# A change to a kernel

A Trainium2 kernel in Tile. Each change is traced through the code before it is run; then its result is given, and at the end why.

## The inputs

From the reference program:

~~~python
D_MODEL = 1024
BATCH = 1
SEQ = 1024
DEPTH = 1
N_MEM = 256
SB_HEADS = 8
SB_HEAD_DIM = 64
SB_WIDTH = SB_HEADS * SB_HEAD_DIM
ML_HEADS = 4
ML_HEAD_DIM = 128
ML_WIDTH = ML_HEADS * ML_HEAD_DIM
ML_CONV = 4
ML_CHUNK = 128
XA_HEADS = 4
XA_HEAD_DIM = 128
XA_WIDTH = XA_HEADS * XA_HEAD_DIM
N_BRANCH = 3
D_FF = 2816
FF_CONV = 3
Q_BLOCK = 128
EPS = 1e-6
IN_SIZES = (SB_WIDTH, SB_WIDTH, SB_WIDTH, ML_WIDTH, ML_WIDTH, ML_WIDTH, ML_WIDTH,
            ML_HEADS, ML_HEADS, XA_WIDTH, N_BRANCH * D_MODEL)
IN_TOTAL = sum(IN_SIZES)
kernel_name = 'stickbreak_mlstm_memxattn_convffn_hybrid'
_drawn_inputs = setup_inputs
def setup_inputs(seed: int = 0) -> dict:
    key = jax.random.key(seed)
    ks = jax.random.split(key, 24)
    def nrm(k, shape, scale):
        return jax.random.normal(k, shape, jnp.float32) * scale
    def gain(k, shape):
        return 1.0 + 0.02 * jax.random.normal(k, shape, jnp.float32)
    return {
        'x': nrm(ks[0], (BATCH, SEQ, D_MODEL), 1.0),
        'mem': nrm(ks[1], (BATCH, N_MEM, D_MODEL), 1.0),
        'g_mix': gain(ks[2], (DEPTH, D_MODEL)),
        'w_in': nrm(ks[3], (DEPTH, D_MODEL, IN_TOTAL), D_MODEL ** -0.5),
        'ml_conv_w': nrm(ks[4], (DEPTH, ML_CONV, 2 * ML_WIDTH), ML_CONV ** -0.5),
        'ml_conv_b': nrm(ks[5], (DEPTH, 2 * ML_WIDTH), 0.01),
        'ml_b_i': nrm(ks[6], (DEPTH, ML_HEADS), 0.1),
        'ml_b_f': jnp.linspace(3.0, 6.0, ML_HEADS, dtype=jnp.float32)[None, :] + nrm(ks[7], (DEPTH, ML_HEADS), 0.1),
        'ml_g_out': gain(ks[8], (DEPTH, ML_HEADS, ML_HEAD_DIM)),
        'g_mem': gain(ks[9], (DEPTH, D_MODEL)),
        'w_mem_kv': nrm(ks[10], (DEPTH, D_MODEL, 2 * XA_WIDTH), D_MODEL ** -0.5),
        'xa_g_q': gain(ks[11], (DEPTH, XA_HEAD_DIM)),
        'xa_g_k': gain(ks[12], (DEPTH, XA_HEAD_DIM)),
        'w_sb_out': nrm(ks[13], (DEPTH, SB_WIDTH, D_MODEL), SB_WIDTH ** -0.5),
        'w_ml_out': nrm(ks[14], (DEPTH, ML_WIDTH, D_MODEL), ML_WIDTH ** -0.5),
        'w_xa_out': nrm(ks[15], (DEPTH, XA_WIDTH, D_MODEL), XA_WIDTH ** -0.5),
        'w_o': nrm(ks[16], (DEPTH, D_MODEL, D_MODEL), D_MODEL ** -0.5),
        'g_ffn': gain(ks[17], (DEPTH, D_MODEL)),
        'w_up': nrm(ks[18], (DEPTH, D_MODEL, 2 * D_FF), D_MODEL ** -0.5),
        'ff_conv_w': nrm(ks[19], (DEPTH, FF_CONV, 2 * D_FF), FF_CONV ** -0.5),
        'ff_conv_b': nrm(ks[20], (DEPTH, 2 * D_FF), 0.01),
        'w_down': nrm(ks[21], (DEPTH, D_FF, D_MODEL), D_FF ** -0.5),
    }
def setup_inputs(seed=0):
    import zlib
    import numpy as np
    out = dict(_drawn_inputs(seed))
    spreads = {}
    factors = {'g_mix': 4.01,
     'ml_conv_b': 64.0,
     'ml_b_i': 200.0,
     'ml_g_out': 96.2,
     'g_mem': 8.0,
     'xa_g_q': 8.0,
     'xa_g_k': 8.0,
     'g_ffn': 13.711,
     'ff_conv_b': 27.327}
    for name, (base, spread) in spreads.items():
        noise = np.random.default_rng([zlib.crc32(name.encode()), seed]).standard_normal(out[name].shape)
        drawn = base * np.exp(spread * noise) if base else spread * noise
        out[name] = __import__('jax').numpy.asarray(drawn.astype(out[name].dtype))
    for name, factor in factors.items():
        out[name] = (out[name] * factor).astype(out[name].dtype)
    return out
~~~

## The kernel

This version passes the check below.

~~~python
import math
from contextlib import ExitStack
import concourse.bass as bass
import concourse.tile as tile
from concourse import mybir
from concourse.masks import make_identity
from concourse._compat import with_exitstack
F32 = mybir.dt.float32
F32R = mybir.dt.float32r
AF = mybir.ActivationFunctionType
ALU = mybir.AluOpType
AX = mybir.AxisListType
PSUM = bass.MemoryType.PSUM
DRAM = bass.MemoryType.DRAM
P = 128
D = 1024
S = 1024
HALF = 512
KT = D // P
NMEM = 256
SBH, SBD = 8, 64
MLH, MLD = 4, 128
XAH, XAD = 4, 128
DFF = 2816
NF = DFF // P
NCH = S // P
EPS = 1e-6
NEG = -1.0
C_GMIX, C_GMEM, C_GFFN, C_CW, C_CB, C_GOUT, C_GQ, C_GK, C_FW, C_FB, C_BI, C_BF, C_END = (
    0, 8, 16, 24, 56, 64, 68, 69, 70, 202, 246, 247, 248)
T_SBQ, T_SBK, T_MLQ, T_MLK, T_MLO, T_XAQ, T_GATE = 0, 4, 8, 12, 16, 20, 24
@with_exitstack
def tile_hybrid_layer(ctx: ExitStack, tc: tile.TileContext, xT, memT, vecs, w_t, w_n, w_kv, w_if,
                      w_br, w_o, w_up, w_dn, outT):
    nc = tc.nc
    const = ctx.enter_context(tc.tile_pool(name="const", bufs=1))
    sb = ctx.enter_context(tc.tile_pool(name="sb", bufs=1))
    ps = ctx.enter_context(tc.tile_pool(name="ps", bufs=2, space=PSUM))
    dr = ctx.enter_context(tc.tile_pool(name="dr", bufs=1, space=DRAM))
    uid = [0]
    def nm(s):
        uid[0] += 1
        return f"{s}_{uid[0]}"
    BUFS = {"h": 16, "pg": 16, "sf": 4, "xk": 1, "xv": 1, "raw": 2, "whi": 2, "wlo": 2, "hf": 8,
            "mw": 8, "sm": 24}
    def T(shape, tag, dt=F32, bufs=None):
        return sb.tile(shape, dt, tag=tag, name=nm(tag), bufs=bufs or BUFS[tag])
    def page(tag="pg", dt=F32):
        return T([P, S], tag, dt)
    def half(dt=F32):
        return T([P, HALF], "hf", dt)
    def small(n, p=P):
        return T([p, n], "sm")
    def bank(tag):
        return ps.tile([P, HALF], F32, tag=tag, name=nm("ps_" + tag), bufs=2)
    def dtile(shape, name):
        return dr.tile(shape, F32, tag=name, name=name)
    def hs(h):
        return slice(h * HALF, (h + 1) * HALF)
    def ts(t):
        return slice(t * P, (t + 1) * P)
    ident = const.tile([P, P], F32, tag="ident", name="ident")
    make_identity(nc, ident)
    ones = const.tile([P, P], F32, tag="ones", name="ones")
    nc.vector.memset(ones, 1.0)
    nhalf = const.tile([P, 8], F32, tag="nhalf", name="nhalf")
    nc.vector.memset(nhalf, -0.5)
    vec = const.tile([P, C_END], F32, tag="vec", name="vec")
    def col(i, n=1):
        return vec[:, i:i + n]
    def split(src, hi, lo, eng=None):
        nc.scalar.activation(hi, src, AF.Copy)
        (eng or nc.vector).tensor_sub(lo, src, hi.bitcast(F32))
    def wsplit(src, tag=None):
        raw = T([P, S], "raw")
        nc.sync.dma_start(raw, src)
        hi = T([P, S], tag or "whi", F32R)
        lo = T([P, S], tag or "wlo", F32R)
        split(raw, hi, lo)
        return hi, lo
    def mm3(out, lh, ll, rh, rl, start, stop):
        nc.tensor.matmul(out, lh, rh, start=start, stop=False)
        nc.tensor.matmul(out, lh, rl, start=False, stop=False)
        nc.tensor.matmul(out, ll, rh, start=False, stop=stop)
    def rstd_cols(ps_cols, n, width):
        c = small(8)[:, :n]
        nc.vector.tensor_scalar(c, ps_cols, 1.0 / width, EPS, op0=ALU.mult, op1=ALU.add)
        r = small(8)[:, :n]
        nc.gpsimd.tensor_tensor(r, c, nhalf[:, :n], op=ALU.pow)
        return r
    def rstd_rows(acc, n):
        nt = n // P
        pc = bank("tr")
        for t in range(nt):
            nc.tensor.matmul(pc[:, t:t + 1], acc[:, ts(t)], ones[:, :1], start=True, stop=True)
        r = rstd_cols(pc[:, :nt], nt, D)
        dg = half()
        for t in range(nt):
            nc.vector.tensor_scalar(dg[:, ts(t)], ident, r[:, t:t + 1], None, op0=ALU.mult)
        pb = bank("tr")
        nc.tensor.matmul(pb[:, :n], ones, dg[:, :n], start=True, stop=True)
        return pb[:, :n]
    def norm_split(src, g, rows, hi, lo):
        n = src.shape[-1]
        t = half()[:, :n]
        nc.vector.scalar_tensor_tensor(t, src, g, rows, op0=ALU.mult, op1=ALU.mult)
        split(t, hi, lo)
    nc.sync.dma_start(vec, vecs)
    mraw = [page() for _ in range(2)]
    for i in range(2):
        nc.sync.dma_start(mraw[i].rearrange("p (k m) -> p k m", k=4),
                          memT[4 * i:4 * i + 4].rearrange("k p m -> p k m"))
    msq = [page() for _ in range(2)]
    for i in range(2):
        nc.scalar.activation(msq[i], mraw[i], AF.Square)
    nc.vector.tensor_add(msq[0], msq[0], msq[1])
    nc.vector.tensor_add(msq[0][:, :512], msq[0][:, :512], msq[0][:, 512:])
    nc.vector.tensor_add(msq[0][:, :256], msq[0][:, :256], msq[0][:, 256:512])
    mrow = rstd_rows(msq[0][:, :NMEM], NMEM)
    mh = [page(dt=F32R) for _ in range(2)]
    ml = [page(dt=F32R) for _ in range(2)]
    for k in range(KT):
        c = slice((k % 4) * NMEM, (k % 4 + 1) * NMEM)
        norm_split(mraw[k // 4][:, c], col(C_GMEM + k), mrow, mh[k // 4][:, c], ml[k // 4][:, c])
    gqk = const.tile([P, 1], F32, tag="gqk", name="gqk")
    nc.vector.tensor_mul(gqk, col(C_GQ), col(C_GK))
    xk = T([P, XAH, NMEM], "xk", bufs=1)
    xv = T([P, 2, XAH * XAD], "xv", bufs=1)
    for which in range(2):
        pm = [bank("pj") for _ in range(2)]
        for b in range(4):
            wh, wl = wsplit(w_kv[which, b])
            for m in range(2):
                for kk in range(2):
                    k = 2 * b + kk
                    c = slice((k % 4) * NMEM + m * P, (k % 4) * NMEM + (m + 1) * P)
                    mm3(pm[m], mh[k // 4][:, c], ml[k // 4][:, c], wh[:, hs(kk)], wl[:, hs(kk)],
                        k == 0, k == KT - 1)
        for m in range(2):
            if which == 1:
                nc.scalar.activation(xv[:, m, :], pm[m], AF.Copy)
                continue
            ss = small(8)
            junk = half()
            for h in range(XAH):
                nc.scalar.activation(junk[:, ts(h)], pm[m][:, ts(h)], AF.Square,
                                     accum_out=ss[:, h:h + 1])
            r = rstd_cols(ss[:, :XAH], XAH, XAD)
            kn = half()
            for h in range(XAH):
                nc.vector.tensor_scalar(kn[:, ts(h)], pm[m][:, ts(h)], r[:, h:h + 1], None, op0=ALU.mult)
            pt = bank("tr")
            for h in range(XAH):
                nc.tensor.transpose(pt[:, ts(h)], kn[:, ts(h)], ident)
            nc.vector.tensor_scalar(xk[:, :, ts(m)], pt.rearrange("p (h m) -> p h m", h=XAH),
                                    gqk, None, op0=ALU.mult)
    hh = [page("h", F32R) for _ in range(KT)]
    hl = [page("h", F32R) for _ in range(KT)]
    for h in (1, 0):
        xr = []
        for i in range(4):
            t = page()
            nc.sync.dma_start(t.rearrange("p (k r) -> p k r", k=2),
                              xT[2 * i:2 * i + 2, :, hs(h)].rearrange("k p r -> p k r"))
            xr.append(t)
        acc = page()
        nc.scalar.activation(acc, xr[0], AF.Square)
        for i in range(1, 4):
            sq = page()
            nc.scalar.activation(sq, xr[i], AF.Square)
            nc.vector.tensor_add(acc, acc, sq)
        nc.vector.tensor_add(acc[:, :HALF], acc[:, :HALF], acc[:, HALF:])
        rows = rstd_rows(acc[:, :HALF], HALF)
        for k in range(KT):
            norm_split(xr[k // 2][:, hs(k % 2)], col(C_GMIX + k), rows, hh[k][:, hs(h)], hl[k][:, hs(h)])
    def proj(src, rh, rl, consume, halves=(1, 0), tag="pj"):
        wh, wl = wsplit(src)
        for h in halves:
            p = bank(tag() if callable(tag) else tag)
            for k in range(KT):
                mm3(p, wh[:, ts(k)], wl[:, ts(k)], rh[k][:, hs(h)], rl[k][:, hs(h)], k == 0, k == KT - 1)
            consume(h, p)
    def proj_in(i, consume):
        proj(w_t[i], hh, hl, consume)
    def proj_nat(which, consume):
        ws = [wsplit(w_n[which, b], "pg") for b in range(4)]
        for t in range(NCH - 1, -1, -1):
            p = bank("pj")
            for k in range(KT):
                wh, wl = ws[k // 2]
                mm3(p, hh[k][:, ts(t)], hl[k][:, ts(t)], wh[:, hs(k % 2)], wl[:, hs(k % 2)],
                    k == 0, k == KT - 1)
            consume(t, p)
    def sb_qk(p):
        qs = [page(dt=F32R) for _ in range(2)]
        ks = [page(dt=F32R) for _ in range(2)]
        kl = page(dt=F32R)
        A, B = slice(0, 64), slice(64, 128)
        def eq(h, b):
            c = hs(h)
            nc.scalar.activation(qs[0][A, c], b[A], AF.Copy)
            nc.scalar.activation(qs[1][B, c], b[B], AF.Copy)
            nc.vector.tensor_sub(qs[0][B, c], b[A], qs[0][A, c].bitcast(F32))
            nc.vector.tensor_sub(qs[1][A, c], b[B], qs[1][B, c].bitcast(F32))
        def ek(h, b):
            c = hs(h)
            nc.scalar.activation(ks[0][A, c], b[A], AF.Copy)
            nc.scalar.activation(ks[1][B, c], b[B], AF.Copy)
            nc.scalar.activation(ks[0][B, c], b[A], AF.Copy)
            nc.scalar.activation(ks[1][A, c], b[B], AF.Copy)
            nc.vector.tensor_sub(kl[A, c], b[A], ks[0][A, c].bitcast(F32))
            nc.vector.tensor_sub(kl[B, c], b[B], ks[1][B, c].bitcast(F32))
        proj_in(T_SBQ + p, eq)
        proj_in(T_SBK + p, ek)
        return qs, ks, kl
    y_d = [dtile([4, P, S], f"y{b}_d") for b in range(3)]
    def store_y(b, j, h, src_ps):
        t = half()
        nc.scalar.activation(t, src_ps, AF.Copy)
        nc.sync.dma_start(y_d[b][j, :, hs(h)], t)
    def sb_attn(p, st):
        qs, ks, kl = st
        pv = None
        for rb in range(NCH - 1, -1, -1):
            n = (NCH - rb) * P
            nb = n // P
            if rb % 4 == 3:
                pv = bank("pv")
            sg, F = [], []
            for a in range(2):
                g, f = page("sf"), page("sf")
                for o in range(0, n, HALF):
                    w = min(HALF, n - o)
                    z = bank("z")
                    c = slice(rb * P + o, rb * P + o + w)
                    nc.tensor.matmul(z[:, :w], qs[a][:, ts(rb)], ks[a][:, c], start=True, stop=False)
                    q = slice(64 * a, 64 * a + 64)
                    nc.tensor.matmul(z[:, :w], qs[a][q, ts(rb)], kl[q, c], start=False, stop=True)
                    nc.scalar.activation(f[:, o:o + w], z[:, :w], AF.Sigmoid, scale=-0.125)
                    nc.scalar.activation(g[:, o:o + w], z[:, :w], AF.Sigmoid, scale=0.125)
                nc.gpsimd.affine_select(out=f[:, :P], in_=f[:, :P], pattern=[[1, P]], compare_op=ALU.is_gt,
                                        fill=1.0, base=0, channel_multiplier=-1)
                nc.gpsimd.affine_select(out=g[:, :P], in_=g[:, :P], pattern=[[1, P]], compare_op=ALU.is_gt,
                                        fill=0.0, base=0, channel_multiplier=-1)
                nc.vector.tensor_tensor_scan(f[:, :n], f[:, :n], f[:, :n], 1.0, op0=ALU.mult, op1=ALU.bypass)
                nc.vector.tensor_mul(g[:, 1:n], g[:, 1:n], f[:, 0:n - 1])
                sg.append(g)
            for o in range(0, nb, 4):
                m = min(4, nb - o)
                wt = []
                for a in range(2):
                    pt = bank("tr")
                    for j in range(m):
                        nc.tensor.transpose(pt[:, ts(j)], sg[a][:, ts(o + j)], ident)
                    t = half()
                    nc.scalar.activation(t[:, :m * P], pt[:, :m * P], AF.Copy)
                    wt.append(t)
                for j in range(m):
                    s = rb + o + j
                    for a in range(2):
                        nc.tensor.matmul(
                            pv[64 * a:64 * a + 64, ts(rb % 4)],
                            sbv[s // 2][:, s % 2, (2 * p + a) * 64:(2 * p + a + 1) * 64],
                            wt[a][:, ts(j)], start=(o + j == 0), stop=(o + j == nb - 1))
            if rb % 4 == 0:
                store_y(0, p, rb // 4, pv)
    st = sb_qk(0)
    sbv = [T([P, 2, HALF], "pg") for _ in range(4)]
    def ev_sbv(t, p):
        nc.scalar.activation(sbv[t // 2][:, t % 2, :], p, AF.Copy)
    proj_nat(0, ev_sbv)
    wraw = T([P, KT, 8], "hf")
    nc.sync.dma_start(wraw, w_if.rearrange("p (k n) -> p k n", n=8))
    wif = T([P, KT, P], "pg", F32R)
    nc.vector.memset(wif.bitcast(F32), 0.0)
    for g in range(2):
        src = wraw[:, :, 4 * g:4 * g + 4]
        hi = wif[:, :, 32 * g:32 * g + 4]
        nc.scalar.activation(hi, src, AF.Copy)
        nc.vector.tensor_sub(wif[:, :, 64 + 32 * g:68 + 32 * g], src, hi.bitcast(F32))
    if_d = dtile([2, MLH, S], "if_d")
    for h in (1, 0):
        p = bank("pj")
        for k in range(KT):
            nc.tensor.matmul(p[:100], wif[:, k, :100], hh[k][:, hs(h)], start=(k == 0), stop=False)
            nc.tensor.matmul(p[:100], wif[:, k, :100], hl[k][:, hs(h)], start=False, stop=(k == KT - 1))
        for g in range(2):
            a, b = half(), half()
            nc.scalar.activation(a[:MLH], p[64 + 32 * g:68 + 32 * g], AF.Copy)
            nc.vector.scalar_tensor_tensor(b[:MLH], p[32 * g:32 * g + 4], vec[:MLH, C_BI + g:C_BI + g + 1],
                                           a[:MLH], op0=ALU.add, op1=ALU.add)
            nc.sync.dma_start(if_d[g, :, hs(h)], b[:MLH])
    R = NCH * MLH
    def rows_tile():
        return T([R, P], "mw")
    gi, gf = rows_tile(), rows_tile()
    for g, t in ((0, gi), (1, gf)):
        nc.sync.dma_start(t, if_d[g].rearrange("h (c t) -> c h t", t=P))
    e = rows_tile()
    nc.scalar.activation(e, gf, AF.Abs)
    nc.scalar.activation(e, e, AF.Exp, scale=-1.0)
    u = rows_tile()
    nc.vector.tensor_scalar(u, e, 1.0, None, op0=ALU.add)
    lu = rows_tile()
    nc.scalar.activation(lu, u, AF.Ln)
    nc.vector.scalar_tensor_tensor(e, u, 1.0, e, op0=ALU.subtract, op1=ALU.subtract)
    nc.vector.reciprocal(u, u)
    nc.vector.tensor_mul(e, e, u)
    nc.vector.tensor_sub(lu, lu, e)
    bcur = rows_tile()
    nc.vector.scalar_tensor_tensor(bcur, gf, 0.0, lu, op0=ALU.min, op1=ALU.subtract)
    def suffix(cur, op):
        s = 1
        while s < P:
            nxt = rows_tile()
            nc.vector.tensor_tensor(nxt[:, :P - s], cur[:, :P - s], cur[:, s:], op=op)
            nc.vector.tensor_copy(nxt[:, P - s:], cur[:, P - s:])
            cur = nxt
            s *= 2
        return cur
    bcum = suffix(bcur, ALU.add)
    ga = T([R, P], "ga", bufs=1)
    nc.vector.tensor_sub(ga, gi, bcum)
    amax = suffix(ga, ALU.max)
    bl_d = dtile([2, R], "bl_d")
    nc.sync.dma_start(bl_d[0].rearrange("(r o) -> r o", o=1), bcum[:, 0:1])
    nc.sync.dma_start(bl_d[1].rearrange("(r o) -> r o", o=1), amax[:, 0:1])
    last = small(16, MLH)
    for g in range(2):
        nc.sync.dma_start(last[:, 8 * g:8 * g + 8].rearrange("h (c o) -> h c o", o=1),
                          bl_d[g].rearrange("(c h o) -> h c o", h=MLH, o=1))
    mp = small(8, MLH)
    nc.vector.memset(mp, 0.0)
    for c in range(NCH - 1, 0, -1):
        nc.vector.tensor_scalar(mp[:, c - 1:c], mp[:, c:c + 1], last[:, 8 + c:9 + c], last[:, c:c + 1],
                                op0=ALU.max, op1=ALU.add)
    mp_d = dtile([NCH, MLH], "mp_d")
    nc.sync.dma_start(mp_d.rearrange("c (h o) -> h c o", o=1), mp.rearrange("h (c o) -> h c o", o=1))
    mprev = small(1, R)
    nc.sync.dma_start(mprev, mp_d.rearrange("c (h o) -> (c h) o", o=1))
    gm = T([R, P], "gm", bufs=1)
    nc.vector.tensor_scalar(gm, amax, mprev, -1.0, op0=ALU.max, op1=ALU.mult)
    ge = rows_tile()
    nc.scalar.activation(ge, gm, AF.Exp, bias=mprev)
    gw = rows_tile()
    nc.scalar.activation(gw, ga, AF.Exp, bias=gm[:, 0:1])
    gfl = rows_tile()
    nc.vector.tensor_sub(gfl, gm, bcum)
    nc.scalar.activation(gfl, gfl, AF.Exp)
    me_d = dtile([2, R, P], "me_d")
    nc.sync.dma_start(me_d[0], gm)
    nc.sync.dma_start(me_d[1], ge)
    pt = bank("tr")
    for i, t in enumerate((ga, gw, gfl)):
        nc.tensor.transpose(pt[:, i * R:(i + 1) * R], t, ident[:R, :R])
    cols = const.tile([P, 3, R], F32, tag="cols", name="cols")
    nc.vector.tensor_copy(cols.rearrange("p a r -> p (a r)"), pt[:, :3 * R])
    for p in range(4):
        sb_attn(p, st)
        if p < 3:
            st = sb_qk(p + 1)
    KAP = (0.5, 0.5 / math.sqrt(MLD))
    cw = const.tile([P, 40], F32, tag="cw", name="cw")
    for g in range(2):
        for a, b, n in ((0, C_CW, 16), (32, C_CB, 4)):
            nc.vector.tensor_scalar(cw[:, a + g * n:a + (g + 1) * n], col(b + g * n, n), KAP[g], None,
                                    op0=ALU.mult)
    def conv(h, p, taps, bias, out, halo):
        n = len(taps)
        nc.scalar.activation(out, p, AF.Identity, bias=bias, scale=taps[0])
        for s in range(1, n):
            nc.vector.scalar_tensor_tensor(out[:, :HALF - s], p[:, s:], taps[s], out[:, :HALF - s],
                                           op0=ALU.mult, op1=ALU.add)
        if h == 1:
            nc.vector.tensor_copy(halo[:, :n - 1], p[:, :n - 1])
        else:
            for s in range(1, n):
                nc.vector.scalar_tensor_tensor(out[:, HALF - s:], halo[:, :s], taps[s], out[:, HALF - s:],
                                               op0=ALU.mult, op1=ALU.add)
    def ml_qk(i):
        out = page()
        g = i // 4
        halo = small(4)
        taps = [cw[:, 4 * i + 3 - s:4 * i + 4 - s] for s in range(4)]
        def ev(h, p):
            y, th = half(), half()
            conv(h, p, taps, cw[:, 32 + i:33 + i], y, halo)
            nc.scalar.activation(th, y, AF.Tanh, scale=0.5 / KAP[g])
            nc.vector.scalar_tensor_tensor(out[:, hs(h)], th, 1.0, y, op0=ALU.add, op1=ALU.mult)
        proj_in(T_MLQ + i, ev)
        return out
    def ml_o(j):
        out = page("sf")
        def ev(h, p):
            c = hs(h)
            nc.scalar.activation(out[:, c], p, AF.Tanh, scale=0.5)
            nc.vector.tensor_scalar(out[:, c], out[:, c], 1.0, 0.5, op0=ALU.add, op1=ALU.mult)
        proj_in(T_MLO + j, ev)
        return out
    def ml_chunk(g, c, q, k, o, state):
        hd = (2 * g, 2 * g + 1)
        me = T([P, 2, 2, P], "hf")
        for i in range(2):
            nc.sync.dma_start(me[:, i].rearrange("p h t -> p (h t)"),
                              me_d[i, 4 * c + 2 * g:4 * c + 2 * g + 2].rearrange("h t -> (h t)")
                              .partition_broadcast(P))
        nc.gpsimd.affine_select(out=me[:, 0], in_=me[:, 0], pattern=[[0, 2], [-1, P]], compare_op=ALU.is_ge,
                                fill=-1e30, base=0, channel_multiplier=1)
        dt_ = T([P, 2, P], "mw")
        qt = T([P, 2, P], "mw")
        for i, h in enumerate(hd):
            r = 4 * c + h
            nc.scalar.activation(dt_[:, i], me[:, 0, i], AF.Exp, bias=cols[:, 0, r:r + 1])
            nc.gpsimd.tensor_mul(qt[:, i], q[i][:, ts(c)], me[:, 1, i])
        pz = bank("z")
        for i in range(2):
            nc.tensor.matmul(pz[:, ts(i)], k[i][:, ts(c)], q[i][:, ts(c)], start=True, stop=True)
        nc.vector.tensor_mul(dt_.rearrange("p h t -> p (h t)"), dt_.rearrange("p h t -> p (h t)"), pz[:, :2 * P])
        vx = vext[c // 2]
        pn = bank("pv")
        first = state[0] is None
        for i, h in enumerate(hd):
            o_ = pn[:, i * 129:(i + 1) * 129]
            if not first:
                nc.tensor.matmul(o_, qt[:, i], state[0][:, i], start=True, stop=False)
            nc.tensor.matmul(o_, dt_[:, i], vx[:, c % 2, h], start=first, stop=True)
        if c > 0:
            kw = T([P, 2, P], "mw")
            pk = bank("tr")
            for i, h in enumerate(hd):
                nc.tensor.transpose(pk[:, ts(i)], k[i][:, ts(c)], ident)
            for i, h in enumerate(hd):
                r = 4 * c + h
                nc.vector.tensor_scalar(kw[:, i], pk[:, ts(i)], cols[:, 1, r:r + 1], None, op0=ALU.mult)
            pst = bank("z")
            for i, h in enumerate(hd):
                nc.tensor.matmul(pst[:, i * 129:(i + 1) * 129], kw[:, i], vx[:, c % 2, h], start=True, stop=True)
            new = T([P, 2, 129], "mst", bufs=2)
            for i in range(2):
                s_ = pst[:, i * 129:(i + 1) * 129]
                if first:
                    nc.vector.tensor_copy(new[:, i], s_)
                else:
                    nc.vector.scalar_tensor_tensor(new[:, i], state[0][:, i], me[:, 1, i, 0:1], s_,
                                                   op0=ALU.mult, op1=ALU.add)
            state[0] = new
        pn2 = pn[:, :258].rearrange("p (h v) -> p h v", h=2)
        rd = small(2)
        r0 = 4 * c + 2 * g
        nc.vector.scalar_tensor_tensor(rd, pn2[:, :, 128], -1.0, cols[:, 2, r0:r0 + 2],
                                       op0=ALU.mult, op1=ALU.max)
        nc.vector.tensor_tensor(rd, rd, pn2[:, :, 128], op=ALU.max)
        nc.vector.reciprocal(rd, rd)
        ss = small(2)
        yn = T([P, 2, P], "mw")
        for i in range(2):
            nc.scalar.activation(yn[:, i], pn2[:, i, :P], AF.Square, scale=rd[:, i:i + 1],
                                 accum_out=ss[:, i:i + 1])
        rr = rstd_cols(ss, 2, MLD)
        for i in range(2):
            nc.vector.tensor_scalar(yn[:, i], pn2[:, i, :P], rd[:, i:i + 1], rr[:, i:i + 1],
                                    op0=ALU.mult, op1=ALU.mult)
        py = bank("tr")
        for i in range(2):
            nc.tensor.transpose(py[:, ts(i)], yn[:, i], ident)
        for i, h in enumerate(hd):
            nc.vector.scalar_tensor_tensor(o[i][:, ts(c)], py[:, ts(i)], col(C_GOUT + h), o[i][:, ts(c)],
                                           op0=ALU.mult, op1=ALU.mult)
    def ml_group_in(g):
        q = [ml_qk(2 * g + i) for i in range(2)]
        k = [ml_qk(4 + 2 * g + i) for i in range(2)]
        return q, k
    def ml_group(g, q, k, o):
        state = [None]
        for c in range(NCH - 1, -1, -1):
            ml_chunk(g, c, q, k, o, state)
        for i in range(2):
            nc.sync.dma_start(y_d[1][2 * g + i], o[i])
    qk = ml_group_in(0)
    vext = [T([P, 2, MLH, 129], "pg") for _ in range(4)]
    for t in vext:
        nc.vector.memset(t[:, :, :, 128:129], 1.0)
    def ev_v(t, p):
        nc.scalar.activation(vext[t // 2][:, t % 2, :, :P], p.rearrange("p (h v) -> p h v", h=MLH), AF.Copy)
    proj_nat(1, ev_v)
    o0 = [ml_o(i) for i in range(2)]
    ml_group(0, *qk, o0)
    qk = ml_group_in(1)
    o1 = [ml_o(2 + i) for i in range(2)]
    def xa_q(h):
        out = page()
        pc = bank("pv")
        def ev(hf, p):
            nc.scalar.activation(out[:, hs(hf)], p, AF.Copy)
            sq = half()
            nc.scalar.activation(sq, p, AF.Square)
            for t in range(4):
                nc.tensor.matmul(pc[:, 4 * hf + t:4 * hf + t + 1], sq[:, ts(t)], ones[:, :1],
                                 start=True, stop=True)
        proj_in(T_XAQ + h, ev)
        r = rstd_cols(pc[:, :8], 8, XAD)
        rs = small(8)
        nc.vector.tensor_scalar(rs, r, 1.0 / math.sqrt(XAD), None, op0=ALU.mult)
        return out, rs
    def xa_attn(h, q, rs):
        for hf in (1, 0):
            pts = [bank("tr") for _ in range(2)]
            for t2 in range(2):
                z = bank("z")
                t0 = 4 * hf + 2 * t2
                for i in range(2):
                    nc.tensor.matmul(z[:, i * NMEM:(i + 1) * NMEM], q[:, ts(t0 + i)], xk[:, h, :],
                                     start=True, stop=True)
                mx, sm = small(2), small(2)
                nc.vector.reduce_max(mx, z.rearrange("p (t m) -> p t m", t=2), axis=AX.X)
                nc.vector.scalar_tensor_tensor(mx, mx, -1.0, rs[:, t0:t0 + 2], op0=ALU.mult, op1=ALU.mult)
                pr = half()
                for i in range(2):
                    c = slice(i * NMEM, (i + 1) * NMEM)
                    nc.scalar.activation(pr[:, c], z[:, c], AF.Exp, bias=mx[:, i:i + 1],
                                         scale=rs[:, t0 + i:t0 + i + 1], accum_out=sm[:, i:i + 1])
                nc.vector.reciprocal(sm, sm)
                for i in range(2):
                    c = slice(i * NMEM, (i + 1) * NMEM)
                    nc.vector.tensor_scalar(pr[:, c], pr[:, c], sm[:, i:i + 1], None, op0=ALU.mult)
                for i in range(2):
                    for m in range(2):
                        nc.tensor.transpose(pts[m][:, ts(2 * t2 + i)],
                                            pr[:, i * NMEM + m * P:i * NMEM + (m + 1) * P], ident)
            pv = bank("pv")
            for m in range(2):
                pT = half()
                nc.scalar.activation(pT, pts[m], AF.Copy)
                nc.tensor.matmul(pv, xv[:, m, ts(h)], pT, start=(m == 0), stop=(m == 1))
            store_y(2, h, hf, pv)
    ml_group(1, *qk, o1)
    for h in range(XAH):
        xa_attn(h, *xa_q(h))
    NG = 12
    gate_d = dtile([NG, P, S], "gate_d")
    def gate(i, store):
        th = {}
        def ev(h, p):
            th[h] = half()
            nc.scalar.activation(th[h], p, AF.Tanh, scale=0.5)
            if store:
                nc.sync.dma_start(gate_d[i, :, hs(h)], th[h])
        proj_in(T_GATE + i, ev)
        return th
    for i in range(NG):
        gate(i, True)
    merged = [page() for _ in range(KT)]
    def get_gate(i):
        if i >= NG:
            return gate(i, False)
        th = {}
        for h in (1, 0):
            th[h] = half()
            nc.sync.dma_start(th[h], gate_d[i, :, hs(h)])
        return th
    ths = {0: get_gate(0)}
    for i in range(3 * KT):
        b, n = i // KT, i % KT
        if i + 1 < 3 * KT:
            ths[i + 1] = get_gate(i + 1)
        if n == 0:
            ys = [wsplit(y_d[b][j], "pg") for j in range(4)]
        if n % 2 == 0:
            wh, wl = wsplit(w_br[b, n // 2])
        th = ths.pop(i)
        for h in (1, 0):
            p = bank("pj")
            for j in range(4):
                c = slice(((n % 2) * 4 + j) * P, ((n % 2) * 4 + j + 1) * P)
                mm3(p, wh[:, c], wl[:, c], ys[j][0][:, hs(h)], ys[j][1][:, hs(h)], j == 0, j == 3)
            dst = merged[n][:, hs(h)]
            if b == 0:
                nc.vector.scalar_tensor_tensor(dst, th[h], 1.0, p, op0=ALU.add, op1=ALU.mult)
            else:
                nc.vector.scalar_tensor_tensor(th[h], th[h], 1.0, p, op0=ALU.add, op1=ALU.mult)
                nc.vector.tensor_add(dst, dst, th[h])
    m_hi = [page("h", F32R) for _ in range(KT)]
    m_lo = [page("h", F32R) for _ in range(KT)]
    for h in (1, 0):
        for n in range(KT):
            split(merged[n][:, hs(h)], m_hi[n][:, hs(h)], m_lo[n][:, hs(h)])
    x1_d = dtile([KT, P, S], "x1_d")
    h2h = [page(dt=F32R) for _ in range(KT)]
    h2l = [page(dt=F32R) for _ in range(KT)]
    for h in (1, 0):
        x1p, x1s = [], []
        acc = half()
        def ev(d):
            def f(h, p):
                xr = half()
                nc.sync.dma_start(xr, xT[d, :, hs(h)])
                if d % 2 == 0:
                    x1p.append(page("sf"))
                x1 = x1p[d // 2][:, hs(d % 2)]
                nc.vector.scalar_tensor_tensor(x1, p, 0.5, xr, op0=ALU.mult, op1=ALU.add)
                nc.sync.dma_start(x1_d[d, :, hs(h)], x1)
                x1s.append(x1)
                if d == 0:
                    nc.scalar.activation(acc, x1, AF.Square)
                else:
                    nc.scalar.activation(xr, x1, AF.Square)
                    nc.vector.tensor_add(acc, acc, xr)
            return f
        for d in range(KT):
            proj(w_o[d], m_hi, m_lo, ev(d), halves=(h,))
        rows = rstd_rows(acc, HALF)
        for k in range(KT):
            norm_split(x1s[k], col(C_GFFN + k), rows, h2h[k][:, hs(h)], h2l[k][:, hs(h)])
    cyc = [0]
    def any_bank():
        cyc[0] += 1
        return ("pj", "z", "tr", "pv")[cyc[0] % 4]
    def ffn_up(f):
        ys = {}
        act = page("h" if f < 16 else ("sf" if f < 20 else ("xk" if f < 21 else "xv")))
        for g in range(2):
            i = g * NF + f
            halo = small(4)
            taps = [col(C_FW + 3 * i + 2 - s) for s in range(3)]
            def ev(h, p):
                y = half()
                conv(h, p, taps, col(C_FB + i), y, halo)
                if g == 0:
                    ys[h] = y
                else:
                    nc.scalar.activation(y, y, AF.Silu)
                    nc.vector.tensor_mul(act[:, hs(h)], y, ys[h])
            proj(w_up[i], h2h, h2l, ev, tag=any_bank)
        return act
    acts = [ffn_up(f) for f in range(NF)]
    for dh in range(2):
        pb = [bank(t) for _ in range(2) for t in ("pj", "z", "tr", "pv")]
        for f2 in range(NF // 2):
            wh, wl = wsplit(w_dn[dh, f2])
            for ff in range(2):
                f = 2 * f2 + ff
                ah, al = page(dt=F32R), page(dt=F32R)
                split(acts[f], ah, al)
                for d in range(4):
                    c = slice(ff * HALF + d * P, ff * HALF + (d + 1) * P)
                    for h in range(2):
                        mm3(pb[2 * d + h], wh[:, c], wl[:, c], ah[:, hs(h)], al[:, hs(h)], f == 0, f == NF - 1)
        for d in range(4):
            for h in range(2):
                dd = 4 * dh + d
                t = half()
                nc.sync.dma_start(t, x1_d[dd, :, hs(h)])
                nc.vector.tensor_add(t, t, pb[2 * d + h])
                nc.sync.dma_start(outT[dd, :, hs(h)], t)
def _lay_out(inp):
    import numpy as np
    f = {k: np.asarray(v) for k, v in inp.items()}
    def tiles(w):
        n = w.shape[1] // P
        return w.reshape(KT, P, n, P).transpose(2, 1, 0, 3).reshape(n, P, KT * P)
    def wide(w):
        return w.reshape(4, 2, P, HALF).transpose(0, 2, 1, 3).reshape(4, P, 2 * HALF)
    def cols(v):
        return v.reshape(-1, P).T
    a = {}
    a["xT"] = f["x"][0][::-1].T.reshape(KT, P, S)
    a["memT"] = f["mem"][0].T.reshape(KT, P, NMEM)
    w = f["w_in"][0]
    o = [0]
    for n in (512, 512, 512, 512, 512, 512, 512, 4, 4, 512, 3072):
        o.append(o[-1] + n)
    sbq, sbk, sbv, mlq, mlk, mlv, mlo, mli, mlf, xaq, gate = (w[:, o[i]:o[i + 1]] for i in range(11))
    a["w_t"] = np.concatenate([tiles(t) for t in (sbq, sbk, mlq, mlk, mlo, xaq, gate)])
    a["w_n"] = np.stack([wide(sbv), wide(mlv)])
    kv = f["w_mem_kv"][0]
    a["w_kv"] = np.stack([wide(kv[:, :512]), wide(kv[:, 512:])])
    a["w_if"] = np.concatenate([mli, mlf], axis=1).reshape(KT, P, 8).transpose(1, 0, 2).reshape(P, KT * 8)
    a["w_br"] = np.stack([
        f[n][0].reshape(4, P, 4, 2, P).transpose(2, 1, 3, 0, 4).reshape(4, P, S)
        for n in ("w_sb_out", "w_ml_out", "w_xa_out")])
    a["w_o"] = tiles(f["w_o"][0])
    a["w_up"] = tiles(f["w_up"][0])
    a["w_dn"] = f["w_down"][0].reshape(NF // 2, 2, P, 2, HALF).transpose(3, 0, 2, 1, 4).reshape(2, NF // 2, P, S)
    z = np.zeros((P, C_END), np.float32)
    z[:, C_GMIX:C_GMIX + 8] = cols(f["g_mix"][0])
    z[:, C_GMEM:C_GMEM + 8] = cols(f["g_mem"][0])
    z[:, C_GFFN:C_GFFN + 8] = cols(f["g_ffn"][0])
    z[:, C_CW:C_CW + 32] = f["ml_conv_w"][0].T.reshape(8, P, 4).transpose(1, 0, 2).reshape(P, 32)
    z[:, C_CB:C_CB + 8] = cols(f["ml_conv_b"][0])
    z[:, C_GOUT:C_GOUT + 4] = f["ml_g_out"][0].T
    z[:, C_GQ] = f["xa_g_q"][0]
    z[:, C_GK] = f["xa_g_k"][0]
    z[:, C_FW:C_FW + 132] = f["ff_conv_w"][0].T.reshape(44, P, 3).transpose(1, 0, 2).reshape(P, 132)
    z[:, C_FB:C_FB + 44] = cols(f["ff_conv_b"][0])
    z[:MLH, C_BI] = f["ml_b_i"][0]
    z[:MLH, C_BF] = f["ml_b_f"][0]
    a["vecs"] = z
    return {k: np.ascontiguousarray(v) for k, v in a.items()}
_ARGS = ("xT", "memT", "vecs", "w_t", "w_n", "w_kv", "w_if", "w_br", "w_o", "w_up", "w_dn")
def kernel(**inputs):
    import numpy as np
    import concourse.bacc as bacc
    from concourse.bass_utils import run_bass_kernel_spmd
    nc = bacc.Bacc("TRN2", target_bir_lowering=False, num_devices=1)
    laid = _lay_out(inputs)
    arrays, args = {}, []
    for name in _ARGS:
        v = laid[name]
        arrays[f"in_{name}_dram"] = v
        args.append(nc.dram_tensor(f"in_{name}_dram", v.shape, mybir.dt.from_np(v.dtype), kind="ExternalInput").ap())
    args.append(nc.dram_tensor("out_0_dram", (KT, P, S), F32, kind="ExternalOutput").ap())
    with tile.TileContext(nc) as tc:
        tile_hybrid_layer(tc, *args)
    r = run_bass_kernel_spmd(nc, [arrays], core_ids=[0])
    o = r.results[0]["out_0_dram"].reshape(D, S)
    return np.ascontiguousarray(o.T[::-1])[None]
~~~

## The check

Each version is built for the chip and then run in the instruction-level simulator with its race detector on. The run must end, and the outputs must be finite and agree with the reference within bounds. A version can fail by a data race, a semaphore race, a deadlock, NaN or inf, wrong values, a read of memory that it has not written, or a refusal by the build. The simulator fills memory that was never written with NaN and refuses most reads of bytes that still belong to an earlier tile. Tile gives a tile its slot at its first write; tiles of one tag take their slots in the order in which the code first writes them, while other ready work may be reordered; a deadlock over slots is found when the kernel is built. The race detector takes semaphore waits and drains, with what follows from them, as order. Queue order serves between TensorE's matmuls and transposes, except in the row-tile case below; on another engine it does not order a compute instruction's write after an earlier compute instruction's read, whatever the distance. It also counts as data races, when nothing orders them, two engines on one PSUM bank and 32-partition quadrant, reads included; two matmuls from different row tiles of one tiling mode into one bank and quadrant; and two Pool instructions in which different Q7 cores both read or both write the same 16 partitions, the cores being counted from each operand's start partition. A wait on an engine's compute instruction covers its earlier compute instructions. Most reads of SBUF or PSUM bytes last written under another tensor's name are refused, padding included.

## Change 1, to the kernel above

~~~diff
--- before.py
+++ after.py
@@ -25,6 +25,7 @@
 NF = DFF // P
 NCH = S // P
 EPS = 1e-6
+NG = 12
 NEG = -1.0
 C_GMIX, C_GMEM, C_GFFN, C_CW, C_CB, C_GOUT, C_GQ, C_GK, C_FW, C_FB, C_BI, C_BF, C_END = (
     0, 8, 16, 24, 56, 64, 68, 69, 70, 202, 246, 247, 248)
@@ -41,14 +42,16 @@
     def nm(s):
         uid[0] += 1
         return f"{s}_{uid[0]}"
-    BUFS = {"h": 16, "pg": 16, "sf": 4, "xk": 1, "xv": 1, "raw": 2, "whi": 2, "wlo": 2, "hf": 8,
-            "mw": 8, "sm": 24}
+    BUFS = {"h": 16, "pg": 16, "sf": 8, "xk": 1, "xv": 1, "raw": 2, "whi": 2, "wlo": 2, "hf": 8,
+            "mw": 8, "sm": 22}
     def T(shape, tag, dt=F32, bufs=None):
         return sb.tile(shape, dt, tag=tag, name=nm(tag), bufs=bufs or BUFS[tag])
     def page(tag="pg", dt=F32):
         return T([P, S], tag, dt)
     def half(dt=F32):
         return T([P, HALF], "hf", dt)
+    def sf(n=HALF):
+        return T([P, n], "sf")
     def small(n, p=P):
         return T([p, n], "sm")
     def bank(tag):
@@ -222,38 +225,42 @@
         qs, ks, kl = st
         pv = None
         for rb in range(NCH - 1, -1, -1):
-            n = (NCH - rb) * P
-            nb = n // P
+            nb = NCH - rb
             if rb % 4 == 3:
                 pv = bank("pv")
-            sg, F = [], []
-            for a in range(2):
-                g, f = page("sf"), page("sf")
-                for o in range(0, n, HALF):
-                    w = min(HALF, n - o)
-                    z = bank("z")
-                    c = slice(rb * P + o, rb * P + o + w)
-                    nc.tensor.matmul(z[:, :w], qs[a][:, ts(rb)], ks[a][:, c], start=True, stop=False)
-                    q = slice(64 * a, 64 * a + 64)
-                    nc.tensor.matmul(z[:, :w], qs[a][q, ts(rb)], kl[q, c], start=False, stop=True)
-                    nc.scalar.activation(f[:, o:o + w], z[:, :w], AF.Sigmoid, scale=-0.125)
-                    nc.scalar.activation(g[:, o:o + w], z[:, :w], AF.Sigmoid, scale=0.125)
-                nc.gpsimd.affine_select(out=f[:, :P], in_=f[:, :P], pattern=[[1, P]], compare_op=ALU.is_gt,
-                                        fill=1.0, base=0, channel_multiplier=-1)
-                nc.gpsimd.affine_select(out=g[:, :P], in_=g[:, :P], pattern=[[1, P]], compare_op=ALU.is_gt,
-                                        fill=0.0, base=0, channel_multiplier=-1)
-                nc.vector.tensor_tensor_scan(f[:, :n], f[:, :n], f[:, :n], 1.0, op0=ALU.mult, op1=ALU.bypass)
-                nc.vector.tensor_mul(g[:, 1:n], g[:, 1:n], f[:, 0:n - 1])
-                sg.append(g)
+            prev = [None, None]
             for o in range(0, nb, 4):
                 m = min(4, nb - o)
+                w = m * P
+                c = slice((rb + o) * P, (rb + o) * P + w)
                 wt = []
                 for a in range(2):
+                    q = slice(64 * a, 64 * a + 64)
+                    g, f = sf(), sf(HALF + 1)
+                    z = bank("z")
+                    nc.tensor.matmul(z[:, :w], qs[a][:, ts(rb)], ks[a][:, c], start=True, stop=False)
+                    nc.tensor.matmul(z[:, :w], qs[a][q, ts(rb)], kl[q, c], start=False, stop=True)
+                    nc.scalar.activation(f[:, 1:w + 1], z[:, :w], AF.Sigmoid, scale=-0.125)
+                    nc.scalar.activation(g[:, :w], z[:, :w], AF.Sigmoid, scale=0.125)
+                    if o == 0:
+                        nc.gpsimd.affine_select(out=f[:, 1:P + 1], in_=f[:, 1:P + 1], pattern=[[1, P]],
+                                                compare_op=ALU.is_gt, fill=1.0, base=0, channel_multiplier=-1)
+                        nc.gpsimd.affine_select(out=g[:, :P], in_=g[:, :P], pattern=[[1, P]],
+                                                compare_op=ALU.is_gt, fill=0.0, base=0, channel_multiplier=-1)
+                        nc.vector.memset(f[:, 0:1], 1.0)
+                        init = 1.0
+                    else:
+                        nc.vector.tensor_copy(f[:, 0:1], prev[a])
+                        init = f[:, 0:1]
+                    nc.vector.tensor_tensor_scan(f[:, 1:w + 1], f[:, 1:w + 1], f[:, 1:w + 1], init,
+                                                 op0=ALU.mult, op1=ALU.bypass)
+                    nc.vector.tensor_mul(g[:, :w], g[:, :w], f[:, 0:w])
+                    prev[a] = f[:, w:w + 1]
                     pt = bank("tr")
                     for j in range(m):
-                        nc.tensor.transpose(pt[:, ts(j)], sg[a][:, ts(o + j)], ident)
+                        nc.tensor.transpose(pt[:, ts(j)], g[:, ts(j)], ident)
                     t = half()
-                    nc.scalar.activation(t[:, :m * P], pt[:, :m * P], AF.Copy)
+                    nc.scalar.activation(t[:, :w], pt[:, :w], AF.Copy)
                     wt.append(t)
                 for j in range(m):
                     s = rb + o + j
@@ -390,11 +397,11 @@
         proj_in(T_MLQ + i, ev)
         return out
     def ml_o(j):
-        out = page("sf")
+        out = {}
         def ev(h, p):
-            c = hs(h)
-            nc.scalar.activation(out[:, c], p, AF.Tanh, scale=0.5)
-            nc.vector.tensor_scalar(out[:, c], out[:, c], 1.0, 0.5, op0=ALU.add, op1=ALU.mult)
+            out[h] = sf()
+            nc.scalar.activation(out[h], p, AF.Tanh, scale=0.5)
+            nc.vector.tensor_scalar(out[h], out[h], 1.0, 0.5, op0=ALU.add, op1=ALU.mult)
         proj_in(T_MLO + j, ev)
         return out
     def ml_chunk(g, c, q, k, o, state):
@@ -464,29 +471,27 @@
         for i in range(2):
             nc.tensor.transpose(py[:, ts(i)], yn[:, i], ident)
         for i, h in enumerate(hd):
-            nc.vector.scalar_tensor_tensor(o[i][:, ts(c)], py[:, ts(i)], col(C_GOUT + h), o[i][:, ts(c)],
-                                           op0=ALU.mult, op1=ALU.mult)
+            oc = o[i][c // 4][:, ts(c % 4)]
+            nc.vector.scalar_tensor_tensor(oc, py[:, ts(i)], col(C_GOUT + h), oc, op0=ALU.mult, op1=ALU.mult)
+            if c % 4 == 0:
+                nc.sync.dma_start(y_d[1][h, :, hs(c // 4)], o[i][c // 4])
     def ml_group_in(g):
         q = [ml_qk(2 * g + i) for i in range(2)]
         k = [ml_qk(4 + 2 * g + i) for i in range(2)]
         return q, k
-    def ml_group(g, q, k, o):
-        state = [None]
-        for c in range(NCH - 1, -1, -1):
-            ml_chunk(g, c, q, k, o, state)
-        for i in range(2):
-            nc.sync.dma_start(y_d[1][2 * g + i], o[i])
-    qk = ml_group_in(0)
+    qk = [ml_group_in(0)]
     vext = [T([P, 2, MLH, 129], "pg") for _ in range(4)]
     for t in vext:
         nc.vector.memset(t[:, :, :, 128:129], 1.0)
     def ev_v(t, p):
         nc.scalar.activation(vext[t // 2][:, t % 2, :, :P], p.rearrange("p (h v) -> p h v", h=MLH), AF.Copy)
     proj_nat(1, ev_v)
-    o0 = [ml_o(i) for i in range(2)]
-    ml_group(0, *qk, o0)
-    qk = ml_group_in(1)
-    o1 = [ml_o(2 + i) for i in range(2)]
+    qk.append(ml_group_in(1))
+    og = [ml_o(i) for i in range(4)]
+    state = [[None], [None]]
+    for c in range(NCH - 1, -1, -1):
+        for g in range(2):
+            ml_chunk(g, c, *qk[g], og[2 * g:2 * g + 2], state[g])
     def xa_q(h):
         out = page()
         pc = bank("pv")
@@ -533,36 +538,36 @@
                 nc.scalar.activation(pT, pts[m], AF.Copy)
                 nc.tensor.matmul(pv, xv[:, m, ts(h)], pT, start=(m == 0), stop=(m == 1))
             store_y(2, h, hf, pv)
-    ml_group(1, *qk, o1)
+    qx = [xa_q(h) for h in range(XAH)]
     for h in range(XAH):
-        xa_attn(h, *xa_q(h))
-    NG = 12
-    gate_d = dtile([NG, P, S], "gate_d")
+        xa_attn(h, *qx[h])
+    EARLY = [i for i in range(3 * KT) if i < NG + 2 and i not in (KT, KT + 1)]
+    gate_d = dtile([len(EARLY), P, S], "gate_d")
     def gate(i, store):
         th = {}
         def ev(h, p):
             th[h] = half()
             nc.scalar.activation(th[h], p, AF.Tanh, scale=0.5)
             if store:
-                nc.sync.dma_start(gate_d[i, :, hs(h)], th[h])
+                nc.sync.dma_start(gate_d[EARLY.index(i), :, hs(h)], th[h])
         proj_in(T_GATE + i, ev)
         return th
-    for i in range(NG):
+    for i in EARLY:
         gate(i, True)
     merged = [page() for _ in range(KT)]
     def get_gate(i):
-        if i >= NG:
+        if i not in EARLY:
             return gate(i, False)
         th = {}
         for h in (1, 0):
             th[h] = half()
-            nc.sync.dma_start(th[h], gate_d[i, :, hs(h)])
+            nc.sync.dma_start(th[h], gate_d[EARLY.index(i), :, hs(h)])
         return th
-    ths = {0: get_gate(0)}
+    ths = {i: get_gate(i) for i in range(2)}
     for i in range(3 * KT):
         b, n = i // KT, i % KT
-        if i + 1 < 3 * KT:
-            ths[i + 1] = get_gate(i + 1)
+        if i + 2 < 3 * KT:
+            ths[i + 2] = get_gate(i + 2)
         if n == 0:
             ys = [wsplit(y_d[b][j], "pg") for j in range(4)]
         if n % 2 == 0:
@@ -587,6 +592,10 @@
     x1_d = dtile([KT, P, S], "x1_d")
     h2h = [page(dt=F32R) for _ in range(KT)]
     h2l = [page(dt=F32R) for _ in range(KT)]
+    def h2_norm(h, acc, x1s):
+        rows = rstd_rows(acc, HALF)
+        for k in range(KT):
+            norm_split(x1s[k], col(C_GFFN + k), rows, h2h[k][:, hs(h)], h2l[k][:, hs(h)])
     for h in (1, 0):
         x1p, x1s = [], []
         acc = half()
@@ -594,9 +603,12 @@
             def f(h, p):
                 xr = half()
                 nc.sync.dma_start(xr, xT[d, :, hs(h)])
-                if d % 2 == 0:
-                    x1p.append(page("sf"))
-                x1 = x1p[d // 2][:, hs(d % 2)]
+                if h == 0 and d < 4:
+                    if d % 2 == 0:
+                        x1p.append(page(("xk", "xv")[d // 2]))
+                    x1 = x1p[-1][:, hs(d % 2)]
+                else:
+                    x1 = sf()
                 nc.vector.scalar_tensor_tensor(x1, p, 0.5, xr, op0=ALU.mult, op1=ALU.add)
                 nc.sync.dma_start(x1_d[d, :, hs(h)], x1)
                 x1s.append(x1)
@@ -608,16 +620,21 @@
             return f
         for d in range(KT):
             proj(w_o[d], m_hi, m_lo, ev(d), halves=(h,))
-        rows = rstd_rows(acc, HALF)
-        for k in range(KT):
-            norm_split(x1s[k], col(C_GFFN + k), rows, h2h[k][:, hs(h)], h2l[k][:, hs(h)])
+            if h == 0 and d == 2:
+                h2_norm(1, *kept)
+        kept = (acc, x1s)
+    h2_norm(0, *kept)
     cyc = [0]
     def any_bank():
         cyc[0] += 1
         return ("pj", "z", "tr", "pv")[cyc[0] % 4]
     def ffn_up(f):
         ys = {}
-        act = page("h" if f < 16 else ("sf" if f < 20 else ("xk" if f < 21 else "xv")))
+        if f < 16 or f >= 20:
+            act = page("h" if f < 16 else ("xk" if f < 21 else "xv"))
+            act = [act[:, hs(0)], act[:, hs(1)]]
+        else:
+            act = [sf(), sf()]
         for g in range(2):
             i = g * NF + f
             halo = small(4)
@@ -629,7 +646,7 @@
                     ys[h] = y
                 else:
                     nc.scalar.activation(y, y, AF.Silu)
-                    nc.vector.tensor_mul(act[:, hs(h)], y, ys[h])
+                    nc.vector.tensor_mul(act[h], y, ys[h])
             proj(w_up[i], h2h, h2l, ev, tag=any_bank)
         return act
     acts = [ffn_up(f) for f in range(NF)]
@@ -640,7 +657,8 @@
             for ff in range(2):
                 f = 2 * f2 + ff
                 ah, al = page(dt=F32R), page(dt=F32R)
-                split(acts[f], ah, al)
+                for h in range(2):
+                    split(acts[f][h], ah[:, hs(h)], al[:, hs(h)])
                 for d in range(4):
                     c = slice(ff * HALF + d * P, ff * HALF + (d + 1) * P)
                     for h in range(2):
~~~

### Trace

1. Hunks in order.
- `NG = 12` moves to module level.
- `BUFS`: "sf" 4→8, "sm" 24→22; new `sf(n=HALF)` makes `[P, n]` tiles of tag "sf".
- `sb_attn`: scores, masks and scan run per block of up to 512 columns; `f` is 513 wide with a carry in column 0. Tags sf, z, tr, hf.
- `ml_o`: two sf half tiles per head.
- `ml_chunk`: gate tile `o[i][c // 4]`, stored to `y_d[1]` at `c % 4 == 0`.
- Both mLSTM groups are projected first; chunks run c outer, g inner with `state[g]`. Tags pg, sf, mw, hf, mst.
- All four `xa_q` precede `xa_attn`. Tags pg, sm, pv.
- Gates: `EARLY` list, new `gate_d` index, prefetch distance 2. Tag hf.
- `x1` goes to sf or xk/xv pages; `h2_norm(1)` is deferred.
- `ffn_up`: `act` is a pair of halves; `split` runs per half.

2. SBUF space, since the total is close to the ≈208 KiB that the Trainium skill, "SBUF — State Buffer", gives as usable per partition. Old sf: 4 × 4096 = 16384 B. New sf is sized to its largest tile: 513 × 4 = 2052 B, padded to 2080 B at 32 B, × 8 = 16640 B, so +256 B. "sm" is sized to `small(16, MLH)` = 64 B; two fewer slots give −128 B. No `page("sf")` remains. Sum after the change:
- h 65536; pg 16 × 4128 (`vext`: 2·4·129·4) = 66048; sf 16640
- xk, xv 8192; raw, whi, wlo 24576; hf 16384; mw 8 × 1024 = 8192
- sm 1408; ga, gm 1024; mst 2 × 1056 = 2112
- const: 512 + 512 + 32 + 992 + 32 + 384 + 160 = 2624

The total is 212736 B against about 212,800 B. It fits with less than 100 B spare.

3. `sb_attn`, values. rb = 7: nb = 1, w = 128, c = 896:1024; `memset(f[:, 0:1], 1.0)` writes column 0 before `tensor_mul(g[:, :w], g[:, :w], f[:, 0:w])` reads it, so g[j] is scaled by the product over columns below j. The old code left g[0] unscaled, which equals a factor 1.0. rb = 3: nb = 5; block o = 4 has m = 1, c = 896:1024, and `prev[a] = f[:, 512:513]` of block 0 is the scanned product of 512 columns. It is copied to column 0 and used as `init`, an SBUF pointer scalar at partition 0. rb = 0: two blocks of 512, last c = 512:1024. The values agree with the old scan.

4. `sb_attn`, slots and banks. Are the carried `f` tiles released in time? rb = 0 writes eight sf tiles. Block 1's `f` needs block 0's `f` of the same a, four tiles back, within eight slots. The `pv` group stays open across blocks, but the matmuls in between go to "z" and "tr" banks, so its written-bits are untouched, and `stop=(o + j == nb - 1)` is unchanged.

5. mLSTM pages. Live "pg" tiles during the chunks: q and k of two groups, 8, plus `vext` 4, so 12 of 16. During `proj_nat(1)`: 4 + 4 + 8 = 16, as before; the eight `ws` pages are released before `ml_group_in(1)` needs four. `og` takes 4 × 2 = 8 sf slots, exactly the count, and no other sf tile is written inside `ml_chunk`. `o[i][c // 4]`: c = 7..4 fill half 1, stored at c = 4; c = 3..0 fill half 0, stored at c = 0; `h` is the global head index. Both halves of `y_d[1][h]` are written.

6. The state tag: `new = T([P, 2, 129], "mst", bufs=2)`, unchanged by the diff, now serves two chains. Does a slot come free for the third tile?
- c = 7, g = 0: `first` holds; `tensor_copy(new[:, i], s_)` writes tile A, slot 1; `state[0][0] = A`.
- c = 7, g = 1: tile B, slot 2; `state[1][0] = B`.
- c = 6, g = 0: tile C. Its first write is `scalar_tensor_tensor(new[:, i], state[0][:, i], me[:, 1, i, 0:1], s_, ...)`, which reads A.

C needs slot 1 or slot 2. A is released only after all its readers, and these include the two instructions that write C. Slot 1 therefore cannot pass to C.

7. Can slot 2 pass to C instead? B's readers lie in c = 6, g = 1: the matmul `nc.tensor.matmul(o_, qt[:, i], state[0][:, i], ...)`, which may run early, and the `scalar_tensor_tensor` that writes tile D from B. That instruction is D's first write, so it needs a slot of "mst" itself, and tiles of one tag are first written in code order, so D follows C. B is released only after D is written. Both c = 6 calls satisfy `c > 0`, so neither write is skipped. In the passing order one chain ran at a time: old state plus new state, two slots. Interleaved, two live states plus one new tile need three. C waits on A or B, A waits on C, B waits on D, D waits on C: a cycle over slots on every schedule.

8. Cross-attention. In code order, four `out` pages live after `vext`, q and k are released. Four `rs` tiles stay live in "sm", with 12 tiles written across the `xa_q` calls, inside 22 slots; `mx`, `sm` pairs are short-lived. Each `pc` bank is read out by `rstd_cols` before `xa_attn` needs "pv".

9. Gates. `EARLY` = 0..7, 10..13, twelve entries; `EARLY.index(10)` = 8 for both store and load. Gates 8, 9 and 14..23 are computed in the loop. Live "hf": three gates × 2 = 6 of 8; `wsplit` uses raw, whi, wlo and pg only. Last trips: i = 21 fetches 23, i = 22 and 23 fetch nothing, and every `ths.pop(i)` finds its entry.

10. Output projection. h = 1 fills eight sf tiles. h = 0, d = 0..3 use `page("xk")` and `page("xv")`, free since `xa_attn`; `h2_norm(1, *kept)` at d = 2 releases the sf tiles before d = 4 needs one. `kept` is bound at the end of the h = 1 trip. Two `acc` tiles plus `xr`, `dg`, `t` stay within eight "hf" slots.

11. FFN. f = 16..19 take eight sf tiles, written h = 1 first; f = 20, 21 take xk and xv after `h2_norm(0)` has read them. Both halves are written before `split(acts[f][h], ...)` reads them.

12. Weighing. Steps 3 to 5 and 8 to 11 close. The space sum fits by less than 100 B, with a small doubt about the exact limit and padding, which would give a refusal for space. The "mst" cycle of steps 6 and 7 holds on every schedule and is met at c = 6, g = 0. The forecast is a deadlock over slots, found when the kernel is built.

Verdict before the run: it deadlocks (chance of passing: 3 in 100).

### Result

The version deadlocked.

~~~text
DeadlockException: Deadlock detected!
Tile hf_1033_5181 (needed by I-5182, InstDMACopy from kernel.py::411) is waiting for a slot of tag 'hf' of pool 'sb' (bufs=8); all of that tag's slots are held by hf_1003_5077, hf_1018_5129, hf_913_4761, hf_928_4813, hf_943_4865, hf_958_4917, hf_973_4969, hf_988_5023.
Tile mst_921_4791 (needed by I-4792, InstTensorScalarPtr from kernel.py::451) is waiting for a slot of tag 'mst' of pool 'sb' (bufs=2); all of that tag's slots are held by mst_891_4689, mst_906_4739.
Tile ps_z_946_4877 (needed by I-4878, InstMatmult from kernel.py::424) is waiting for a slot of tag 'z' of pool 'ps' (bufs=2); all of that tag's slots are held by ps_z_920_4788, ps_z_935_4840.
Tile ps_pj_1132_5559 (needed by I-5560, InstMatmult from kernel.py::85) is waiting for a slot of tag 'pj' of pool 'ps' (bufs=2); all of that tag's slots are held by ps_pj_1120_5481, ps_pj_1122_5513.
Tile whi_1154_5711 (needed by I-5713, InstActivation from kernel.py::75) is waiting for a slot of tag 'whi' of pool 'sb' (bufs=2); all of that tag's slots are held by whi_1130_5555, whi_1142_5633.
Tile raw_1282_6216 (needed by I-6217, InstDMACopy from kernel.py::79) is waiting for a slot of tag 'raw' of pool 'sb' (bufs=2); all of that tag's slots are held by raw_1153_5709, raw_1275_6154.
If the tiles on a line above must be live at the same time, raise bufs= for their tag or give some of them another tag.
  line 730, in kernel: with tile.TileContext(nc) as tc:
~~~

## Trying a fix

Steps 6 and 7 found this: mst_921 is tile C, needed by I-4792 (line 451); mst_891 and mst_906 are A and B, holding both "mst" slots. The interleaved chunk loop set it off. A repair must supply at least three state slots; a third "mst" slot exceeds step 2's space.

~~~diff
--- before.py
+++ after.py
@@ -443,5 +443,5 @@
             for i, h in enumerate(hd):
                 nc.tensor.matmul(pst[:, i * 129:(i + 1) * 129], kw[:, i], vx[:, c % 2, h], start=True, stop=True)
-            new = T([P, 2, 129], "mst", bufs=2)
+            new = T([P, 2, 129], "pg")
             for i in range(2):
                 s_ = pst[:, i * 129:(i + 1) * 129]
~~~

Twelve of sixteen "pg" slots are live during the chunks, so two states and a new one make 15. A state takes 1032 B of a 4128 B slot, and step 2's total falls by 2112 B to 210624 B. The xa_q pages are first written after every state, so they cannot take slots ahead of the chunks. The other waits should clear with the cycle. The remaining risk is a second fault hidden behind a build that never finished. Chance of passing: 88 in 100.

The patched version passed the check.

The run confirms that the build completes and the simulated values pass with state tiles in "pg"; the patched version was not run on a chip. The patch cures the fault and keeps the interleaving. It gives up "pg" slots that early `xa_q` pages could take. "A repair must supply at least three state slots" is too strong: an update in place in `new = T([P, 2, 129], ...)` would need two.

## Why change 1 failed

The rule is from the check's description: a tile takes its slot at its first write, in code order within a tag. Two live states, plus a new tile written from one of them, need three slots. Before the change `ml_group` ran one chain at a time, so one old state and one new fitted `bufs=2`. The other tags' lines are likely work queued behind this cycle; they cleared in the passing run without a change to their `bufs`.

On a chip. The build stops while the instructions are being ordered, so no program exists and nothing reaches a chip.

The trace in hindsight. Steps 6 and 7 decided it, and the verdict of a deadlock held. The passing run does not settle the space doubt of step 12: the patch removes the "mst" tag, so the total that was built is 2112 B below step 2's 212736 B by the trace's own sum. The patched version carries the code of steps 3 to 5 and 8 to 11 unchanged through the simulator's check, though step 5's count of 12 "pg" tiles during the chunks rises to as many as 15.

To carry over. When two recurrences that ran one after the other are interleaved, recount every tag that holds carried state, including a `bufs=` written at the allocation outside the diff. Where the chains share one tag and each state tile is written from its predecessor, the tag needs one slot per live chain plus one, unless the states are updated in place.
